# A change to a kernel

A Trainium2 kernel in raw Bass. Each change is traced through the code before it is run; then its result is given, and at the end why.

## The inputs

From the reference program:

~~~python
D_MODEL = 1024
BATCH = 1
SEQ = 512
DEPTH = 1
CHUNK = 64
Q_BLOCK = 128
ROPE_THETA = 10000.0
NORM_EPS = 1e-6
DA_HEADS = 4
DA_QK_DIM = 64
DA_V_DIM = 2 * DA_QK_DIM
DA_WIDTH = DA_HEADS * DA_V_DIM
HG_HEADS = 4
HG_DIM = 128
HG_WIDTH = HG_HEADS * HG_DIM
RW_HEADS = 8
RW_DIM = 64
RW_WIDTH = RW_HEADS * RW_DIM
RW_DECAY_LORA = 64
RW_A_LORA = 64
RW_V_LORA = 32
RW_GATE_LORA = 128
RW_GN_EPS = 64e-5
RW_COLS = (RW_WIDTH, RW_WIDTH, RW_WIDTH, RW_DECAY_LORA, RW_A_LORA, RW_GATE_LORA)
RW_SHIFT_WIDTH = sum(RW_COLS)
RW_SPLIT_IDX = tuple(np.cumsum(RW_COLS)[:-1].tolist())
N_BRANCHES = 3
FFN_HIDDEN = -(-8 * D_MODEL // (3 * 256)) * 256
ADA_WIDTH = 6 * D_MODEL
COL_SIZES = (
    2 * DA_HEADS * DA_QK_DIM, 2 * DA_HEADS * DA_QK_DIM, DA_WIDTH,
    HG_WIDTH, HG_WIDTH, HG_WIDTH, HG_WIDTH,
    RW_SHIFT_WIDTH,
    N_BRANCHES * D_MODEL,
)
IN_COLS = sum(COL_SIZES)
SPLIT_IDX = tuple(np.cumsum(COL_SIZES)[:-1].tolist())
~~~

The reference program's inputs, by name, type and shape:

~~~text
x: float32 [1, 512, 1024]
c: float32 [1, 1024]
positions: int32 [1, 512]
ada_w: float32 [1, 1024, 6144]
ada_b: float32 [1, 6144]
norm_mix_w: float32 [1, 1024]
norm_ffn_w: float32 [1, 1024]
w_in: float32 [1, 1024, 8448]
da_lambda: float32 [1, 4, 64]
da_subln_w: float32 [1, 128]
hg_lb: float32 [1, 512]
hg_norm_w: float32 [1, 128]
rw_mu: float32 [1, 1792]
rw_w0: float32 [1, 512]
rw_w2: float32 [1, 64, 512]
rw_a0: float32 [1, 512]
rw_a2: float32 [1, 64, 512]
rw_g2: float32 [1, 128, 512]
rw_k_k: float32 [1, 512]
rw_k_a: float32 [1, 512]
rw_r_k: float32 [1, 8, 64]
rw_gn_w: float32 [1, 512]
rw_gn_b: float32 [1, 512]
rw_v0: float32 [0, 512]
rw_v1: float32 [0, 512, 32]
rw_v2: float32 [0, 32, 512]
w_branch_a: float32 [1, 512, 1024]
w_branch_b: float32 [1, 512, 1024]
w_branch_c: float32 [1, 512, 1024]
w_out: float32 [1, 1024, 1024]
ffn_w_in: float32 [1, 1024, 5632]
ffn_w_out: float32 [1, 2816, 1024]
final_norm_w: float32 [1024]
~~~

## The kernel

This version passes the check below. Parts that the changes do not touch are left out, as marked.

~~~python
from contextlib import ExitStack
import concourse.bass as bass
from concourse import mybir
# ... lines 4 to 9 stand in the diff
AX_X = mybir.AxisListType.X
P = 128
D = 1024
T = 512
KC = D // P
TB = T // P
FFN = 2816
EPS = 1e-6
GN_EPS = 64e-5
DECAY = 0.6065306597126334
LAM_INIT = 0.2
TWO_PI = 6.283185307179586
TURN = (6.28125, 0.0019350051879882812, 3.0198680e-07)
ROUND = 12582912.0
LEVELS = 7
RW_LEVELS = 6
PAIRS = T // P
DA_Q, DA_K, DA_V, HG_F, HG_I, HG_Q, HG_G, RW_U, GATES = 0, 512, 1024, 1536, 2048, 2560, 3072, 3584, 5376
V_MU, V_W0, V_A0, V_KK, V_KA, V_RK, V_GNW, V_GNB, V_HGN, V_SUB, V_NM, V_NF, V_C, V_ADAB = (
# ... lines 29 to 35 stand in the diff
    + [(("rw sums", n, x_), 4) for n in range(3) for x_ in range(2)]
    + [("rw pro", 4)] + [((what, i), 1) for i in range(1, 4) for what in ("rw first", "rw lev")] + [(("rw lev", 4), 2)]
    + [((what, c), n) for c in range(PAIRS - 1) for what, n in (("rw lo", 2), ("rw mid", 1), ("rw gap", 1), ("rw hi", 2))]
    + [(("rw fin", k), n) for k, n in enumerate((1, 1, 4, 2, 2))]
    + [("rw mean", 4), ("rw bv", 2), ("rw var", 2), ("rw g", 8), ("rw past", 8), ("rw end", 0)],
    [(("hg z", 0), 4), (("hg z", 1), 4)] + [(("hg sc", lev), 2) for lev in range(1, LEVELS + 1)]
    + [("hg past", 4), ("hg left", 2)] + [(("hg tok", c), 2) for c in range(TB)] + [("hg ss", 4), ("hg end", 0)],
    [(("da", t), 4 if t % 8 in (2, 5) else 2) for t in range(4 * TB)] + [(("da", 4 * TB + 1), 4), (("da", 4 * TB + 2), 4)]
    + [("da end", 0)],
]
E_Z, E_HQ, E_HG, E_QK, E_RW, N_EARLY = 0, 4, 8, 12, 32, 52
def e_gates(j):
    return 20 + 6 * j + (8 if j >= 2 else 0)
def early_parts():
    parts = []
    for u in range(N_EARLY):
        if E_RW <= u < E_RW + 8:
            parts += [(u // 2, u, 2 * x_, "rw", x_ == 0, x_ == 1) for x_ in range(2)]
        else:
            parts += [(u // 2, u, 2 * x_, "h", x_ == 0, x_ == 3) for x_ in range(4)]
    return parts
def stretch(place):
    total = 0
    for number, places in enumerate(EARLY):
        end = total + sum(n for _, n in places)
        for name, n in places:
            if name == place:
                return number, total, end
            total += n
    raise KeyError(place)
def panels_before(part):
    parts = early_parts()
    return parts[part][0] if part < len(parts) else N_EARLY // 2
ADA = (0, 4, 1, 5, 2, 6, 3, 7) + tuple(range(12, 20)) + tuple(range(8, 12)) + tuple(range(20, 24))
FFN_LATE = 3
COND = 6
LATE_WITH = (0, 0, 2, 2, 2, 2, 2)
RAW = 3
RING = 2
LOG_AND_EXP = 6
DOWN = 6
BANKS = 8
def panel_stream(w_in, ada_w, wbr, w_out, f_in, f_out):
    def stationary(w, col, kc=KC):
        return w.rearrange("(k p) n -> p k n", p=P)[:, 0:kc, col:col + 256]
    def moving(w, half, col):
        return w.rearrange("(k p) n -> p k n", p=P)[:, 4 * half:4 * half + 4, col:col + 512]
    first = [("first", stationary(ada_w, 256 * n)) for n in ADA[:8]]
    late = [("ada", stationary(ada_w, 256 * n)) for n in ADA[8:]]
    rw = [("w", stationary(w_in, RW_U + 256 * n)) for n in range(7)]
    out = first[:2] + rw[:1] + first[2:4] + rw[1:2] + first[4:]
    for n in range(2, 7):
        out += rw[n:n + 1] + [late.pop(0) for _ in range(LATE_WITH[n])]
    early = [("w", stationary(w_in, base + 256 * n)) for base in (HG_F, HG_Q, HG_G) for n in range(2)]
    early += [("w", stationary(w_in, DA_Q + 256 * n)) for n in range(4)]
    gates = [("w", stationary(w_in, GATES + D * g + 256 * j)) for j in range(4) for g in range(3)]
    early += gates[:6] + [("w", stationary(wbr[2], 256 * j, 4)) for j in range(4)] + gates[6:]
    at_hg, at_da = (panels_before(stretch(place)[1]) for place in ("rw end", "hg end"))
    fin = panels_before(stretch(("rw fin", 2))[1]) + 1
    out += early[:fin + 1] + [late.pop(0) for _ in range(2)] + early[fin + 1:at_hg]
    out += [("w", moving(w_in, half, HG_I)) for half in range(2)]
    out += early[at_hg:at_da]
    out += [("w", moving(w_in, half, DA_V)) for half in range(2)]
    out += early[at_da:]
    out += [("w", stationary(w, 256 * j, 4)) for j in range(4) for w in wbr[:2]]
# ... lines 101 to 134 left out
def bank_plan():
# ... lines 136 to 139 left out
    for q in range(4):
        b.add("row", 2 * q)
        b.add("row", 2 * q + 1)
# ... lines 143 to 253 left out
        b.add("da v", tb, bank=(0, 1, 4, 5)[tb])
    early(2)
    b.rotate(4)
    for t in range(-2, 4 * TB + 3):
        if t >= 6 and t % 4 == 2:
            b.add("da ss", (t - 6) // 4, bank=4)
        if t + 2 < 4 * TB:
            for m in range(2):
                b.add("da s", t + 2, m, bank=(2, 3, 0, 1)[(2 * t + m) % 4])
        if 0 <= t < 4 * TB:
            b.add("da pt", t, bank=4)
    for h in range(4):
        b.add("da o", h, bank=5 + h % 2)
    b.rotate(8)
    for j in range(4):
        for g in range(2):
            for m in range(2):
                b.add("branch", j, g, m)
    for n in range(2):
        for tb in range(TB):
            b.add("out", n, tb)
    for kc in range(KC):
        b.add("h", 1, 0, kc, bank=kc % 7)
    for m in range(2):
        b.add("ffn", 0, 0, m, bank=1 + m)
    for kc in range(KC):
        b.add("h", 1, 1, kc, bank=(3, 4, 5, 6, 7, 0, 3, 4)[kc])
    for j in range(FFN // 256):
        for which in range(2):
            for m in range(2):
                if j or which:
                    b.add("ffn", j, which, m)
            if which == 0 and j >= FFN_LATE:
                late_ada()
    for tb in range(TB):
        for n in range(2):
            b.add("down", tb, n)
    assert not late
    return b
def panel_ends():
    ends = [("bank", ("rw", 2 * n + 1)) for n in range(7)]
    early = [("bank", ("early", 2 * q + 1)) for q in range(N_EARLY // 2)]
    at_hg, at_da = (panels_before(stretch(place)[1]) for place in ("rw end", "hg end"))
    ends += early[:at_hg] + [("panel used", 1), ("bank", ("hg v", TB - 1))]
    ends += early[at_hg:at_da] + [("panel used", 2), ("bank", ("da v", TB - 1))]
    ends += early[at_da:]
    ends += [("bank", ("branch", j, g, 1)) for j in range(4) for g in range(2)]
    ends += [("panel used", 3), ("bank", ("out", 0, TB - 1))] + 2 * [("bank", ("out", 1, TB - 1))]
    for j in range(FFN // 256):
        ends += [("bank", ("ffn", j, which, 1)) for which in range(2)]
    ends += [("down k", 2 * j + 2) for j in range(FFN // 256)]
    return ends
def build(nc, x, ada_w, w_in, wba, wbb, wbc, w_out, f_in, f_out, w2, a2, g2,
          vecs, consts, levels, gate_b, final_w, lam, positions, out):
    panels = panel_stream(w_in, ada_w, (wba, wbb, wbc), w_out, f_in, f_out)
    plan = bank_plan()
    with ExitStack() as ctx:
        def sb(name, shape, dt=F32):
            return ctx.enter_context(nc.sbuf_tensor(name, shape, dt))
        raw = sb("raw", [P, RAW, 2048])
        raw_low = nc.alloc_sbuf_tensor_at("raw_low", [P, RAW, 2048], F32R, offset=nc.sbuf_base - RAW * 2048 * 4)
        whi = sb("whi", [P, RING, 2048], F32R)
        wlo = sb("wlo", [P, RING, 2048], F32R)
        h_place = [nc.sbuf_base]
# ... lines 318 to 324 stand in the diff
        ca = sb("ca", [P, KC])
        small = sb("small", [P, 160])
        ada_cols = sb("ada_cols", [P, 48])
        gmul = sb("gmul", [P, 2, KC])
        gate_row = sb("gate_row", [P, 2, D])
        ada_acc = sb("ada_acc", [P, 2, 2, 256])
        stage = gate_row[:, 1, :].rearrange("p (s t) -> p s t", s=2)
        early_out = nc.dram_tensor("early_out", (N_EARLY, P, T), F32, kind="Internal").ap()
        base = -(-nc.sbuf_base // 64) * 64
        size = (nc.sbuf_usable_end - base) // 64 * 64 - 64
        sb("arena_fence", [P, size // 4 - 16])
        def at(name, kb, shape, dt=F32):
            n = 2 if dt == U8 else 4
            for extent in shape[1:]:
                n *= extent
            assert kb * 1024 + n <= size, (name, kb + n / 1024, size / 1024)
            return nc.alloc_sbuf_tensor_at(name, shape, dt, offset=base + int(kb * 1024))
        x_in = at("x_in", 0, [P, TB, D])
        x_norm = at("x_norm", 16, [P, TB, D])
        h_tmp = at("h_tmp", 32, [P, 2, T])
        ca_wide = at("ca_wide", 44, [P, KC, 32])
        cond = [at(f"cond{n}", 48 + 8 * n, [P, KC, 256]) for n in range(COND)]
        third_hi = at("third_hi", 80, [P, 2048], F32R)
        third_lo = at("third_lo", 88, [P, 2048], F32R)
        lev_f32 = at("lev_f32", 40, [P, 2 * RW_LEVELS + 1, 64])
        oc_hi = at("oc_hi", 0, [P, 4, T], F32R)
        oc_lo = at("oc_lo", 8, [P, 4, T], F32R)
        R = at("R", 16, [P, 4, T])
        K = at("K", 24, [P, 4, T])
        V = at("V", 32, [P, 4, T])
        A = at("A", 40, [P, 4, T])
        B = at("B", 48, [P, 4, T])
        gate_lo = at("gate_lo", 56, [P, T])
        norms = at("norms", 58, [8, T])
        norm_hi = at("norm_hi", 66, [8, T], F32R)
        norm_lo = at("norm_lo", 68, [8, T], F32R)
        bonus_hi = at("bonus_hi", 58, [8, T], F32R)
        bonus_lo = at("bonus_lo", 60, [8, T], F32R)
        select = at("select", 97, [8, T], F32R)
        lora_w = at("lora_w", 60, [P, 2, T])
        lora_in = at("lora_in", 64, [P, T])
        u_prev = at("u_prev", 66, [P, 2, T + 1])
        decay = at("decay", 72, [P, 4, T])
        shifted = at("shifted", 80, [P, 32, 65])
        cum = at("cum", 88.125, [P, 4, T])
        squares = at("squares", 0, [P, 4, T])
        kfac = at("kfac", 8, [P, 4, T])
        restart = at("restart", 8, [P, T])
        AR = at("AR", 0, [P, 4, 8, 2, 64])
        BK = at("BK", 72, [P, 4, 8, 2, 64])
        X = at("X", 16, [P, 8, 64])
        LX = at("LX", 18, [P, 8, 64])
        XT = [at("XT0", 20, [P, 8, 64]), at("XT1", 22, [P, 8, 64])]
        UV = [[at(f"UV{p}{ab}", 24 + 4 * p + 2 * ab, [P, T]) for ab in range(2)] for p in range(2)]
        SC = [[at(f"SC{p}{ab}", 40 + 8 * p + 4 * ab, [P, 8, P]) for ab in range(2)] for p in range(2)]
        KBtok = [at(f"KBtok{ab}", 88.25 + 2 * ab, [P, T]) for ab in range(2)]
        rhs_u = at("rhs_u", 92.25, [P, 2, 256])
        M = at("M", 94.25, [P, 4, 64])
        epi = at("epi", 48, [P, 4, T])
        epi2 = at("epi2", 72, [P, 4, T])
        ob_hi = at("ob_hi", 16, [P, 4, T], F32R)
        ob_lo = at("ob_lo", 24, [P, 4, T], F32R)
        Z = at("Z", 40, [P, 4, T])
        Hb = at("Hb", 24, [P, 4, T])
# ... lines 389 to 415 left out
        sg += [nc.alloc_sbuf_tensor_at(f"sg{2 + n}", [P, 3, 2, T], F32, offset=place)[:, :, :, :] for n, place in enumerate(h_place)]
        br = [at("br0", 12, [P, 2, T])[:, :, :], at("br1", 72, [P, 2, T])[:, :, :]]
        br += [nc.alloc_sbuf_tensor_at(f"br{2 + n}", [P, 2, T], F32, offset=place + 12 * 1024)[:, :, :]
# ... lines 419 to 540 left out
        s_x_in = [sem(f"x_in{tb}") for tb in range(TB)]
        s_x1_ready = sem("x1_ready")
        s_x2_ready = sem("x2_ready")
        s_y_ready = sem("y_ready")
        counts = {}
        def up(semaphore):
            counts[semaphore.name] = counts.get(semaphore.name, 0) + 1
            return counts[semaphore.name]
        def bank_of(*use):
            return psum[plan.of[use][0]]
        def full(*use):
            bank, k = plan.of[use]
            return bank_full[bank], k + 1
        def free_sem(*use):
            return bank_free[plan.of[use][0]]
        def freed(*use):
            bank, k = plan.of[use]
            return bank_free[bank], k + 1
        weights = [n for n, (kind, _) in enumerate(panels) if kind == "w"]
        ends = panel_ends()
        assert len(ends) == len(weights)
        first_at = [i for i, (kind, _) in enumerate(panels) if kind == "first"]
        streamed = [i for i, (kind, _) in enumerate(panels) if kind != "first"]
        def taken_by(i):
            return streamed.index(i) + 1
        def raw_place(i):
            return streamed.index(i) % RAW, streamed.index(i) // RAW + 1
        slots, freed_by = panel_slots()
        last_hi, last_lo = (tile[:, 0:4, :].rearrange("p k t -> p (k t)") for tile in (hhi, hlo))
        in_place = own_panel()
        hi_slots = [whi[:, 0, :], whi[:, 1, :], spare_hi[:, :], last_hi, third_hi[:, :], up_hi[:, :]]
        lo_slots = [wlo[:, 0, :], wlo[:, 1, :], spare_lo[:, :], last_lo, third_lo[:, :], raw_low[:, raw_place(weights[in_place])[0], :]]
        def cond_released(eng, f):
            eng.wait_ge(*full("row", f))
        def slot_released(eng, m):
            kind, what = ends[m]
            if kind == "bank":
                eng.wait_ge(*full(*what))
            else:
                eng.wait_ge({"panel used": s_panel_used, "down k": s_down_k}[kind], what)
        def ada_slot(n):
            return ADA.index(n) % 2
        def loaded(eng, n):
            if n in first_at:
                f = first_at.index(n)
                eng.wait_ge(s_cond_in[f], 16)
                return cond[f % COND][:, :, :].rearrange("p k n -> p (k n)")
            place, uses = raw_place(n)
            eng.wait_ge(raw_loaded[place], 16 * uses)
            a, cols = panels[n][1].shape[1:]
            return raw[:, place, 0:a * cols]
        def spilled(u):
            return s_spilled[u % 2], 16 * (u // 2 + 1)
        def split_by(place):
            number, part, end_ = stretch(place)
            return 8 + 2 * number + min(panels_before(part) + 1, panels_before(end_))
        def bcast(ap, *shape):
            return ap.to_broadcast(list(shape))
        def second_ring(n):
            return h_tmp2[:, n % 2, 256 * (n // KC):256 * (n // KC) + 256]
        def second_half(tile, n):
            return tile[:, n % KC, 256 * (n // KC):256 * (n // KC) + 256]
        def second_by_act(n):
            return n % 2 == 0 if n >= KC else n % 3 == 0
        def blocks(tile):
            return tile[:, :, :].rearrange("p a (b t) -> p (a b) t", t=P)
        ident = cst[:, C_ID:C_ID + P]
        ones = cst[:, C_ONES:C_ONES + P]
        pair_ones = cst[:, C_BLK:C_BLK + P]
        SS_HALF = 92
        SS, RSTD, OM_MU, OM_KA, BLAST, HLAST, MX, RS, LR, NLAM, SUBW, NB, SUM, FAC = (
            0, 4, 8, 22, 42, 74, 90, 96, 98, 100, 101, 104, 110, 116)
        def col(k, n=1):
            return small[:, k:k + n]
        def blk16(k):
            return small[:, k:k + 16]
        HALF = (slice(0, 64), slice(64, 128))
        def chunks(tile):
            return tile[:, :, :].rearrange("p a (c t) -> p (a c) t", t=64)
        O = AR[:, :, :, :, :].rearrange("p a c w t -> p (a c) w t")[:, :, 0, :]
        def o_rows(hl):
            return O[:, 8 * hl:8 * hl + 8, :]
        def halves(tile, s):
            return tile[:, :, :].rearrange("p a (n s) -> p (a n) s", s=2 * s)
        def by_chunk(ap):
            return ap.rearrange("p (c t) -> p c t", t=64)
        block = ctx.enter_context(nc.Block())
        @block.sync
        def _(sp):
            sp.dma_start(vrow[:, :], vecs).then_inc(s_vectors_in, 16)
            sp.dma_start(cst[:, 0:N_FIRST], consts[:, 0:N_FIRST]).then_inc(s_constants_in, 16)
            for tb in range(TB):
                sp.dma_start(x_in[:, tb, :], x[tb * P:tb * P + P, :]).then_inc(s_x_in[tb], 16)
            for n, (kind, src) in enumerate(panels):
                if kind == "first":
                    f = first_at.index(n)
                    if f >= COND:
                        cond_released(sp, f - COND)
                    sp.dma_start(cond[f % COND][:, :, :], src).then_inc(s_cond_in[f], 16)
                    continue
                place = raw_place(n)[0]
                if taken_by(n) > RAW:
                    sp.wait_ge(s_panel_taken, taken_by(n) - RAW)
                if taken_by(n) - RAW == taken_by(weights[in_place]):
                    slot_released(sp, in_place)
                a, cols = src.shape[1:]
                dst = raw[:, place, 0:a * cols].rearrange("p (a n) -> p a n", a=a)
                sp.dma_start(dst, src).then_inc(raw_loaded[place], 16)
            for tb in range(TB):
                for n in range(2):
                    cols_ = slice(n * T, n * T + T)
                    sp.wait_ge(s_y_ready, 2 * tb + n + 1)
                    sp.dma_start(out[tb * P:tb * P + P, cols_], y[:, tb, cols_]).then_inc(s_stored, 16)
            sp.wait_ge(s_stored, 16 * 2 * TB)
        @block.gpsimd
        def _(pool):
            pool.wait_ge(*full("row", 7))
            pool.dma_start(cst[:, N_FIRST:NCONST], consts[:, N_FIRST:NCONST]).then_inc(s_constants_late, 16)
            pool.dma_start(lev_f32[:, :, :], levels.rearrange("p (l c) -> p l c", c=64)).then_inc(s_masks_in, 16)
            def gate_bias(g):
                pool.dma_start(gate_row[:, g, :], gate_b[3 * D * g + 2 * D:3 * D * g + 3 * D].rearrange(
                    "(a n) -> a n", a=1).to_broadcast([P, D])).then_inc(s_gate_bias_in, 16)
            gate_bias(0)
            pool.dma_start(lora_w[0:64, 0, :], w2).then_inc(s_lora_in, 16)
            pool.dma_start(lora_w[64:128, 0, :], a2).then_inc(s_lora_in, 16)
            pool.dma_start(lora_w[:, 1, :], g2).then_inc(s_lora_in, 16)
            pool.wait_ge(s_masks_in, 16)
            nc.gpsimd.tensor_copy(lev64[:, :, :], lev_f32[:, :, :]).then_inc(s_masks, 1)
            pool.wait_ge(s_masks, up(s_masks))
            pool.wait_ge(s_constants_late, 16)
            nc.gpsimd.tensor_copy(select[:, :], cst[0:8, C_SELT:C_SELT + T]).then_inc(s_rw_select, 1)
            pool.wait_ge(s_rw_select, up(s_rw_select))
            pool.wait_ge(s_rw_state, 1)
            pool.dma_start(pos_i[:, :], positions.rearrange("(a n) -> a n", a=1).to_broadcast([P, T])
# ... lines 675 to 718 left out
        def _(act):
# ... lines 720 to 751 left out
            def norm_root(k, tb, src, dst):
# ... lines 753 to 758 left out
                do(col(RSTD + tb), col(SS + tb), ACT.Sqrt, scale=1.0 / D, bias=cst[:, C_EPS:C_EPS + 1])\
# ... lines 760 to 768 left out
            def row(f):
                act.wait_ge(*full("row", f))
                if f >= 2:
                    act.wait_ge(*full("ada", ADA[f - 2]))
                do(ada_acc[:, f % 2, 0, :], bank_of("row", f)[:, 0:256], ACT.Copy).then_inc(free_sem("row", f), 1)
                act.wait_ge(*freed("row", f))
# ... lines 775 to 811 left out
            row(0)
            row(1)
# ... lines 814 to 817 left out
            row(2)
            row(3)
# ... lines 820 to 823 left out
            row(4)
            row(5)
            first_h(4)
            first_h(5)
            row(6)
            row(7)
# ... lines 830 to 976 left out
            for c in range(4):
                act.wait_ge(*full("rw var", c))
                ps = bank_of("rw var", c)
                do(epi[:, c, :], ps[:, :], ACT.Ln, scale=1.0 / 64, bias=cst[:, C_GEPS:C_GEPS + 1])\
# ... lines 981 to 1037 left out
            for ab, rows in enumerate(HALF):
                do(ST[rows, :, :, 64 * ab:64 * ab + 64], near[rows, :, :, :], ACT.Copy).then_inc(s_hg_near, 1)
                act.wait_ge(s_hg_near, up(s_hg_near))
            do(ST[HALF[1], :, :, 0:64].rearrange("p c h t -> p (c h) t"),
               bcast(cst[HALF[1], C_ONES:C_ONES + 64].unsqueeze(1), 64, 16, 64), ACT.Copy, scale=0.0).then_inc(s_hg_near, 1)
# ... lines 1043 to 1072 left out
            for h in range(4):
                act.wait_ge(*full("hg ss", h))
                ps = bank_of("hg ss", h)
                do(Z[:, h, :], ps[:, :], ACT.Ln, scale=1.0 / P, bias=cst[:, C_EPS:C_EPS + 1])\
# ... lines 1077 to 1094 left out
            for t_ in range(4 * TB + 5):
# ... lines 1096 to 1125 left out
                elif h >= 0 and t_ % 4 == 2:
                    act.wait_ge(*full("da ss", h))
                    ps = bank_of("da ss", h)
                    do(att2[:, :], ps[:, :], ACT.Ln, scale=1.0 / P, bias=cst[:, C_EPS:C_EPS + 1])\
# ... lines 1130 to 1193 left out
            for tb in range(TB):
                half_squares(tb, 0)
                do(col(SS_HALF), col(SS + tb), ACT.Identity, scale=1.0 / D, bias=cst[:, C_EPS:C_EPS + 1])\
# ... lines 1197 to 1203 left out
        def _(dve):
# ... lines 1205 to 1231 left out
            def ada_out(n):
# ... lines 1233 to 1235 left out
                if section in (2, 5):
                    dve.wait_ge(s_gate_bias_in, 16 * (1 + section // 3))
                    row = gate_row[:, section // 3, (n % 4) * 256:(n % 4) * 256 + 256]
                    tt(row, ps[:, 0:256], row, ALU.add).then_inc(free_sem("ada", n), 1)
# ... lines 1240 to 1447 left out
            def lmask(i, upper, rows=slice(0, P)):
                return bcast(lev64[rows, 2 * i + upper, :].unsqueeze(1), rows.stop - rows.start, 8, 64)
            def angles(x_):
                dst = ang[:, x_, :]
                if x_:
# ... lines 1453 to 1455 left out
                    ts(ang[:, 2, :], ang[:, 2, :], cst[:, C_FREQ:C_FREQ + 1], ALU.mult).then_inc(s_dve_step, 1)
# ... lines 1457 to 1474 left out
            id8 = bcast(cst[:, C_ID64:C_ID64 + 64].unsqueeze(1), P, 8, 64)
            fac = col(FAC, 32).rearrange("p (a c) -> p a c", c=8)
            def begin_inverse(n):
                v.tensor_copy(XT[n % 2][:, :, :], id8).then_inc(s_dve_step, 1)
                dve.wait_ge(s_dve_step, up(s_dve_step))
                for ab in range(2):
                    for g in range(2):
                        dve.wait_ge(*full("rw sc", n, ab, g))
                        ps = bank_of("rw sc", n, ab, g)
                        mask = cst[:, C_MASK + P * ab:C_MASK + P * ab + P]
# ... lines 1485 to 1630 left out
            def gather(lev, row):
                mask = bcast(lev64[:, row, :].unsqueeze(1), P, 8, 64)
# ... lines 1633 to 1850 left out
        def _(pe):
# ... lines 1852 to 1863 left out
            def end(instruction, *use):
                instruction.then_inc(bank_full[plan.of[use][0]], 1)
            def mm(out_, lhsT, rhs, start=True, stop=True):
                return t.matmul(out_, lhsT, rhs, start=start, stop=stop, skip_group_check=True)
# ... lines 1868 to 1872 left out
            def split3(ps, w, x_, first, last):
                mm(ps, w[0], x_[0], first, False)
                mm(ps, w[0], x_[1], False, False)
                return mm(ps, w[1], x_[0], False, last)
# ... lines 1877 to 1904 left out
            def ada(n):
                if n < 8:
                    pe.wait_ge(*freed("row", ADA.index(n)))
# ... lines 1908 to 1912 left out
                if n // 4 in (2, 5):
                    for x_ in range(2):
                        last = mm(ps[:, 0:256], ones, acc[:, x_, :], x_ == 0, x_ == 1)
                else:
                    for m in range(2):
                        for x_ in range(parts):
                            last = mm(ps[:, m:m + 1], acc[:, x_, P * m:P * m + P], ones[:, 0:1], x_ == 0, x_ == parts - 1)
# ... lines 1920 to 1959 left out
            end(t.transpose(ps[:, 0:NVEC], vrow[:, :], cst[0:NVEC, C_ID:C_ID + NVEC]), "vectors")
            def row(f):
                src = loaded(pe, first_at[f]).rearrange("p (k n) -> p k n", k=KC)
                ps = begin("row", f)
                for k in range(KC):
                    rows = slice(32 * (k % 4), 32 * (k % 4) + 32)
                    last = mm(ps[rows, 0:256], ca_wide[:, k, :], src[:, k, :], k < 4, k >= KC - 4)
                end(last, "row", f)
# ... lines 1968 to 1982 left out
            def constants_alone(count):
                for _ in range(count):
                    mm(units[0][0][:, 0:256], ident, cst[:, 0:256])
            constants_alone(16)
            pe.wait_ge(s_ca_wide, 1)
            row(0)
            transposes((0, 1))
            row(1)
# ... lines 1991 to 1993 left out
            row(2)
            first = [first_half(0)]
            unit_part(first[0], 0, units[0], (0,))
            row(3)
# ... lines 1998 to 2004 left out
            row(4)
            row(5)
# ... lines 2007 to 2013 left out
            row(6)
            row(7)
# ... lines 2016 to 2032 left out
            for c in range(4):
                ps = begin("rw w", c)
                end(mm(ps[:, :], lora_w[0:64, 0, c * P:c * P + P], lora_in[0:64, :]), "rw w", c)
                ps = begin("rw a", c)
                end(mm(ps[:, :], lora_w[64:128, 0, c * P:c * P + P], lora_in[64:128, :]), "rw a", c)
# ... lines 2038 to 2040 left out
            for c in range(4):
                last = mm(ps[0:8, :], cst[:, C_SEL + 8 * c:C_SEL + 8 * c + 8], squares[:, c, :], c == 0, c == 3)
# ... lines 2043 to 2047 left out
            for c in range(4):
                ps = begin("rw kn", c)
                mm(ps[:, :], select[:, P * c:P * c + P], norm_hi[:, :], True, False)
                end(mm(ps[:, :], select[:, P * c:P * c + P], norm_lo[:, :], False, True), "rw kn", c)
# ... lines 2052 to 2055 left out
            for c in range(4):
                last = mm(ps[0:8, :], cst[:, C_SEL + 8 * c:C_SEL + 8 * c + 8], decay[:, c, :], c == 0, c == 3)
# ... lines 2058 to 2069 left out
            def start_inverse(n):
                for ab in range(2):
                    ps = [begin("rw sc", n, ab, g) for g in range(2)]
                    for hl in range(4):
                        for g in range(2):
                            last = mm(ps[g][:, P * hl:P * hl + P], rows64(BK, g, hl, 2 * n + ab), rows64(AR, g, hl, 2 * n + ab))
                            if hl == 3:
                                end(last, "rw sc", n, ab, g)
            def level_t(n, i):
# ... lines 2079 to 2083 left out
                for head in range(8):
                    for ab in range(2):
                        new = HALF[1 - ab]
                        last = mm(ps[new, 64 * head:64 * head + 64], SC[n % 2][ab][new, head, 0:64], X[new, head, :])
                end(last, "rw t", n, i)
            def level_p(n, i):
# ... lines 2090 to 2092 left out
                if i < RW_LEVELS - 1:
                    ps = begin("rw p", n, i)
                    for head in range(8):
                        for new in HALF:
                            last = mm(ps[new, 64 * head:64 * head + 64], XT[n % 2][new, head, :], LX[new, head, :])
# ... lines 2098 to 2100 left out
                for head in range(8):
                    for new in HALF:
                        last = mm(ps[new, 64 * head:64 * head + 64], LX[new, head, :], XT[n % 2][new, head, :])
# ... lines 2104 to 2112 left out
            def read_values(c, ab):
# ... lines 2114 to 2119 left out
                for g in range(2):
                    for hl in range(4):
                        mm(ps[g][new, 64 * hl:64 * hl + 64], sc[:, 4 * g + hl, 0:64], uv[:, head_cols(hl, g)], hl == 0, False)
            def read_state(c, ab):
# ... lines 2124 to 2126 left out
                for hl in range(4):
                    for g in range(2):
                        last = mm(ps[g][new, 64 * hl:64 * hl + 64], AR[HALF[g], hl, 2 * c + ab, 0, :], M[HALF[g], hl, :], False, True)
# ... lines 2130 to 2133 left out
            def out_state(c, ab):
                ps = bank_of("rw o", c) if ab else begin("rw o", c)
                for hl in range(4):
                    for g in range(2):
                        mm(ps[HALF[g], out_cols(hl, ab)], M[HALF[g], hl, :], AR[HALF[g], hl, 2 * c + ab, 1, :],
                           ab == 0 and hl == 0, False)
            def out_chunk(c, ab):
                ps = bank_of("rw o", c)
                for hl in range(4):
                    for g in range(2):
                        last = mm(ps[HALF[g], out_cols(hl, ab)], UV[c % 2][ab][:, head_cols(hl, g)],
# ... lines 2145 to 2147 left out
            def new_values(c, ab):
# ... lines 2149 to 2153 left out
                for g in range(2):
                    for hl in range(4):
                        last = mm(ps[new, head_cols(hl, g)], XT[c % 2][new, 4 * g + hl, :], rhs_u[new, g, 64 * hl:64 * hl + 64])
                end(last, "rw u", c, ab)
            def write_state(c, ab):
# ... lines 2159 to 2161 left out
                for hl in range(4):
                    for g in range(2):
                        last = mm(ps[HALF[g], 64 * hl:64 * hl + 64], KBtok[ab][:, head_cols(hl, g)], UV[c % 2][ab][:, head_cols(hl, g)])
# ... lines 2165 to 2233 left out
            for c in range(4):
                ps = begin("rw mean", c)
                end(mm(by_chunk(ps[:, :]), pair_ones, o_rows(c)), "rw mean", c)
            early("rw bv")
            for c in range(4):
                ps = begin("rw bv", c)
                mm(ps[:, :], select[:, P * c:P * c + P], bonus_hi[:, :], True, False)
                end(mm(ps[:, :], select[:, P * c:P * c + P], bonus_lo[:, :], False, True), "rw bv", c)
            early("rw var")
            pe.wait_ge(s_rw_sq, 1)
            for c in range(4):
                ps = begin("rw var", c)
                end(mm(ps[:, :], pair_ones, epi[:, c, :]), "rw var", c)
            pe.wait_ge(s_rw_lora, 2)
            for c in range(4):
                ps = begin("rw g", c)
                end(mm(ps[:, :], lora_w[:, 1, c * P:c * P + P], gate_lo[:, :]), "rw g", c)
# ... lines 2251 to 2255 left out
            for lev in range(LEVELS):
# ... lines 2257 to 2262 left out
                        pe.wait_ge(s_hg_e_rel, 2 * lev - 1)
                else:
                    pe.wait_ge(s_hq_in, 16)
                q, k_ = q_lev if lev else Hq, k_lev if lev > 1 else Hk
                for half in range(2):
                    ps = begin("hg sc", lev, half)
                    for c in range(2):
                        for h in range(4):
                            for ab, rows in enumerate(HALF):
                                toks = slice((4 * half + 2 * c + ab) * 64, (4 * half + 2 * c + ab) * 64 + 64)
                                last = mm(ps[rows, 256 * c + 64 * h:256 * c + 64 * h + 64], k_[:, h, toks], q[:, h, toks])
                    end(last, "hg sc", lev, half)
            early(("hg sc", LEVELS))
            pe.wait_ge(s_hg_lev, LEVELS)
            pe.wait_ge(s_hg_e_rel, 2 * LEVELS - 1)
            for half in range(2):
                ps = begin("hg x", half)
                for c in range(2):
                    for h in range(4):
                        t0 = (2 * half + c) * P
                        last = mm(ps[HALF[0], 256 * c + 64 * h:256 * c + 64 * h + 64], k_lev[:, h, t0:t0 + 64],
                                  q_lev[:, h, t0 + 64:t0 + P])
                end(last, "hg x", half)
            early("hg past")
            early("hg left")
            pe.wait_ge(s_hg_e_left, 4 * (TB - 1))
            for c in range(TB - 1):
                ps = begin("hg tok", c)
                for h in range(4):
                    last = t.transpose(ps[:, h * P:h * P + P], Hk[:, h, c * P:c * P + P], ident)
                end(last, "hg tok", c)
            early(("hg tok", 0))
            for c in range(TB - 1):
                pe.wait_ge(*freed("hg tok", c))
                ps = begin("hg s", c)
                for h in range(4):
                    last = mm(ps[:, h * P:h * P + P], k_tok[:, c, h * P:h * P + P], Hv[:, c, h * P:h * P + P])
                end(last, "hg s", c)
            early(("hg tok", 1))
            pe.wait_ge(s_hg_near, 3)
            for half in range(2):
                pe.wait_ge(*freed("hg x", half))
            pe.wait_ge(s_hg_q_b, 1)
            for c in range(TB):
                if c == 2:
                    early(("hg tok", 2))
                if c:
                    pe.wait_ge(*freed("hg s", c - 1))
                ps = begin("hg o", c)
                for h in range(4):
                    o, v_ = ps[:, h * P:h * P + P], Hv[:, c, h * P:h * P + P]
                    last = mm(o, v_, ST[:, c, h, :], True, c == 0)
                    if c:
                        last = mm(o, Hs[:, c, h, :], Hq[:, h, c * P:c * P + P], False, True)
                end(last, "hg o", c)
            early(("hg tok", 3))
            early("hg ss")
            pe.wait_ge(s_hg_sq, 1)
            for h in range(4):
                ps = begin("hg ss", h)
                end(mm(ps[:, :], ones, k_lev[:, h, :]), "hg ss", h)
            def scores(t_):
                h, i = divmod(t_, TB)
                n = (i + 1) * P
                ps = [begin("da s", t_, m) for m in range(2)]
# ... lines 2328 to 2335 stand in the diff
                    scores(0)
            moving_units(h_in, [("da v", tb) for tb in range(TB)], past_block=first_scores)
            scores(1)
            for t_ in range(4 * TB + 3):
                if t_ >= 6 and t_ % 4 == 2:
                    pe.wait_ge(s_da_sq, (t_ - 6) // 4 + 1)
                    ps = begin("da ss", (t_ - 6) // 4)
                    end(mm(ps[:, :], ones, att2[:, :]), "da ss", (t_ - 6) // 4)
                if t_ + 2 < 4 * TB:
                    scores(t_ + 2)
                if ("da", t_) in dict(EARLY[2]):
                    early(("da", t_))
                if 1 <= t_ <= 4 * TB:
                    h, i = divmod(t_ - 1, TB)
                    pe.wait_ge(*freed("da pt", t_ - 1))
                    if i == 0:
                        po = begin("da o", h)
                    for j in range(i + 1):
                        last = mm(po[:, i * P:i * P + P], v_tok[:, j, h * P:h * P + P],
                                  probT[(t_ - 1) % 2][:, j * P:j * P + P], j == 0, j == i)
                    if i == TB - 1:
                        end(last, "da o", h)
                if t_ < 4 * TB:
                    pe.wait_ge(s_da_p, t_ + 1)
                    ps = begin("da pt", t_)
                    for j in range(t_ % TB + 1):
                        last = t.transpose(ps[:, j * P:j * P + P], prob[:, t_ % 3, 0, j * P:j * P + P], ident)
                    end(last, "da pt", t_)
            pe.wait_ge(s_da_lo, 4)
            for j in range(4):
                for g, source in enumerate(((oa_hi, oa_lo), (ob_hi, ob_lo))):
                    slot = next_panel()
                    for m in range(2):
                        stationary_unit(slot, m, source, 4, "branch", j, g, m)
            tiles = [begin("out", 0, tb) for tb in range(TB)]
            for half in range(2):
                slot = next_panel()
                for tb, ps in enumerate(tiles):
                    for k in range(4):
                        kk, cols_, toks = 4 * half + k, slice(T * k, T * k + T), slice(tb * P, tb * P + P)
                        if tb == 0:
                            pe.wait_ge(s_merged, kk + 1)
                        last = split3(ps[:, :], (mg_hi[:, kk, toks], mg_lo[:, kk, toks]),
                                      (hi_slots[slot][:, cols_], lo_slots[slot][:, cols_]), kk == 0, kk == KC - 1)
                    if half:
                        end(last, "out", 0, tb)
                if not half:
                    last.then_inc(s_panel_used, 1)
            out_slots = [next_panel(), next_panel()]
            for tb in range(TB):
                if tb == 3:
                    second_transposes(0, range(6))
                ps = begin("out", 1, tb)
                for kk in range(KC):
                    slot, cols_, toks = out_slots[kk // 4], slice(T * (kk % 4), T * (kk % 4) + T), slice(tb * P, tb * P + P)
                    last = split3(ps[:, :], (mg_hi[:, kk, toks], mg_lo[:, kk, toks]),
                                  (hi_slots[slot][:, cols_], lo_slots[slot][:, cols_]), kk == 0, kk == KC - 1)
                end(last, "out", 1, tb)
            second_transposes(0, range(6, 8))
            slot = next_panel()
            first = [begin("ffn", 0, 0, m) for m in range(2)]
            def first_units(q, kcs):
                toks = slice(256 * q, 256 * q + 256)
                for kc in kcs:
                    pe.wait_ge(s_h_lo, 8 + 8 * q + kc + 1)
                    for m, ps in enumerate(first):
                        at_ = slice(256 * kc + P * m, 256 * kc + P * m + P)
                        last = split3(ps[:, toks], (hi_slots[slot][:, at_], lo_slots[slot][:, at_]),
                                      (hhi[:, kc, toks], hlo[:, kc, toks]), kc == 0, kc == KC - 1)
                        if q and kc == KC - 1:
                            end(last, "ffn", 0, 0, m)
            first_units(0, range(6))
            second_transposes(1, range(6))
            first_units(0, range(6, KC))
            first_units(1, range(2))
            second_transposes(1, range(6, 8))
            first_units(1, range(2, KC))
            for j in range(FFN // 256):
                for which in range(2):
                    if j or which:
                        slot = next_panel()
                        for m in range(2):
                            stationary_unit(slot, m, h_in, KC, "ffn", j, which, m)
                    if which == 0 and FFN_LATE <= j < FFN_LATE + 4:
                        late_ada()
            tiles = [[begin("down", tb, n) for n in range(2)] for tb in range(TB)]
            def down(slot, kk, tb, n):
                toks, col0 = slice(tb * P, tb * P + P), D * (kk % 2) + T * n
                return split3(tiles[tb][n][:, :], (d_hi[:, kk % DOWN, toks], d_lo[:, kk % DOWN, toks]),
                              (hi_slots[slot][:, col0:col0 + T], lo_slots[slot][:, col0:col0 + T]), kk == 0, kk == FFN // P - 1)
            for kk in range(FFN // P - 4):
                if kk % 2 == 0:
                    slot = next_panel()
                pe.wait_ge(s_d_lo, kk + 1)
                for tb in range(TB):
                    for n in range(2):
                        last = down(slot, kk, tb, n)
                last.then_inc(s_down_k, 1)
            last_slots = [next_panel(), next_panel()]
            pe.wait_ge(s_d_lo, FFN // P)
            for tb in range(TB):
                for n in range(2):
                    for kk in range(FFN // P - 4, FFN // P):
                        last = down(last_slots[(kk - (FFN // P - 4)) // 2], kk, tb, n)
                    end(last, "down", tb, n)
def constants():
    import numpy as np
    c = np.zeros((P, NCONST), np.float32)
    i = np.arange(P)
    c[:, C_ID:C_ID + P] = np.eye(P)
    c[:, C_ONES:C_ONES + P] = 1.0
    c[:, C_BLK:C_BLK + P] = i[:, None] // 64 == i[None, :] // 64
    j = np.arange(64)
    strict, incl = j[:, None] < j[None, :], j[:, None] <= j[None, :]
    k_part, b_part = np.hstack([strict, incl]), np.hstack([-1.0 * strict, incl])
# ... lines 2451 to 2459 stand in the diff
    for b in range(4):
        c[:, C_SEL + 8 * b + 2 * b] = i < 64
        c[:, C_SEL + 8 * b + 2 * b + 1] = i >= 64
        c[2 * b, C_SELT + P * b:C_SELT + P * b + 64] = 1.0
        c[2 * b + 1, C_SELT + P * b + 64:C_SELT + P * b + P] = 1.0
    lev = np.zeros((P, 2 * RW_LEVELS + 1, 64), np.float32)
    i64 = i % 64
    for n in range(RW_LEVELS):
        s = 1 << n
        same = i64[:, None] // (2 * s) == j[None, :] // (2 * s)
        lev[:, 2 * n, :] = same & (i64[:, None] % (2 * s) >= s) & (j[None, :] % (2 * s) < s)
        lev[:, 2 * n + 1, :] = same & (i64[:, None] % (2 * s) < s) & (j[None, :] % (2 * s) >= s)
    lev[:, 2 * RW_LEVELS, :] = i64[:, None] == j[None, :]
    return c, lev.reshape(P, -1)
def kernel(**inputs):
    import numpy as np
    import concourse.bacc as bacc
    from concourse.bass_utils import run_bass_kernel_spmd
    a = {k: np.ascontiguousarray(v) for k, v in inputs.items()}
    names = ("rw_mu", "rw_w0", "rw_a0", "rw_k_k", "rw_k_a", "rw_r_k", "rw_gn_w", "rw_gn_b",
             "hg_norm_w", "da_subln_w", "norm_mix_w", "norm_ffn_w", "c", "ada_b")
    vecs = np.concatenate([a[n].reshape(-1, P) for n in names])
    consts, levels = constants()
    arrays = {
        "x": a["x"][0], "ada_w": a["ada_w"][0], "w_in": a["w_in"][0],
        "w_a": a["w_branch_a"][0], "w_b": a["w_branch_b"][0], "w_c": a["w_branch_c"][0],
        "w_out": a["w_out"][0], "f_in": a["ffn_w_in"][0], "f_out": a["ffn_w_out"][0],
        "w2": a["rw_w2"][0], "a2": a["rw_a2"][0], "g2": a["rw_g2"][0],
        "vecs": vecs, "consts": consts, "levels": levels,
        "gate_b": a["ada_b"][0], "final_w": a["final_norm_w"], "lam": a["da_lambda"].reshape(-1),
        "positions": a["positions"][0],
    }
    nc = bacc.Bacc("TRN2", target_bir_lowering=False, num_devices=1)
    aps = [nc.dram_tensor(f"in_{k}", v.shape, mybir.dt.from_np(v.dtype), kind="ExternalInput").ap()
           for k, v in arrays.items()]
    aps.append(nc.dram_tensor("out_x", (T, D), F32, kind="ExternalOutput").ap())
    build(nc, *aps)
    r = run_bass_kernel_spmd(nc, [{f"in_{k}": v for k, v in arrays.items()}], core_ids=[0])
    return r.results[0]["out_x"].reshape(1, T, D)
~~~

## The check

Each version is built for the chip and then run in the instruction-level simulator with its race detector on. The run must end, and the outputs must be finite and agree with the reference within bounds. A version can fail by a data race, a semaphore race, a deadlock, NaN or inf, wrong values, a read of memory that it has not written, or a refusal by the build. The simulator fills memory that was never written with NaN and refuses most reads of bytes that still belong to an earlier tile.

## Change 1, to the kernel above

~~~diff
--- before.py
+++ after.py
@@ -4,6 +4,7 @@
 F32 = mybir.dt.float32
 F32R = mybir.dt.float32r
 U8 = mybir.dt.uint8
+BF16 = mybir.dt.bfloat16
 I32 = mybir.dt.int32
 ALU = mybir.AluOpType
 ACT = mybir.ActivationFunctionType
@@ -29,7 +30,7 @@
     0, 14, 18, 22, 26, 30, 34, 38, 42, 43, 44, 52, 60, 68)
 NVEC = 116
 C_ID, C_ONES, C_FREQ, C_EPS, C_GEPS, C_HPI, N_FIRST = 0, 128, 256, 257, 258, 259, 260
-C_BLK, C_MASK, C_MA, C_MB, C_ID64, C_SEL, C_SELT = 260, 388, 644, 772, 900, 964, 996
+C_BLK, C_MASK, C_MA, C_MB, C_ID64, C_SEL, C_SELT = 260, 388, 644, 708, 772, 836, 868
 NCONST = C_SELT + 512
 EARLY = [
     [("rw lora", 4), ("rw kk", 4)] + [(("rw kn", x_), 4) for x_ in range(2)]
@@ -318,7 +319,9 @@
         hhi = sb("hhi", [P, KC, T], F32R)
         h_place.append(nc.sbuf_base)
         hlo = sb("hlo", [P, KC, T], F32R)
+        cst_place = nc.sbuf_base
         cst = sb("cst", [P, NCONST])
+        causal = nc.alloc_sbuf_tensor_at("causal", [P, 2, P], BF16, offset=cst_place + 4 * C_MA)
         lev64 = sb("lev64", [P, 2 * RW_LEVELS + 1, 64], U8)
         vrow = sb("vrow", [NVEC, P])
         vc = sb("vc", [P, NVEC])
@@ -2328,8 +2331,7 @@
                 for m, rows in enumerate(HALF):
                     mm(ps[m][:, 0:n], qk[rows, 0, h, i * P:i * P + P], qk[rows, 1, h, 0:n], True, False)
                 for m, rows in enumerate(HALF):
-                    end(mm(ps[m][:, n - P:n], cst[rows, C_MA:C_MA + P], cst[rows, C_MB:C_MB + P], False, True),
-                        "da s", t_, m)
+                    end(mm(ps[m][:, n - P:n], causal[rows, 0, :], causal[rows, 1, :], False, True), "da s", t_, m)
             def first_scores(tb):
                 if tb == 2:
                     pe.wait_ge(s_roped, 2)
@@ -2451,9 +2453,11 @@
     c[:, C_MASK:C_MASK + P] = np.vstack([k_part, b_part])
     c[:, C_MASK + P:C_MASK + 2 * P] = np.vstack([b_part, k_part])
     c[:, C_ID64:C_ID64 + 64] = np.vstack([np.eye(64), np.eye(64)])
+    ONE, FAR = 0x3F803F80, 0xF180F180
+    bits = c.view(np.uint32)
     for row in (0, 64):
-        c[row, C_MA:C_MA + 64] = 1.0
-        c[row, C_MB + 64:C_MB + P] = -2.0 ** 100
+        bits[row, C_MA:C_MA + 32] = ONE
+        bits[row, C_MB + 32:C_MB + 64] = FAR
     c[:, C_FREQ] = np.float32(10000.0) ** (-(2 * (i % 32)).astype(np.float32) / np.float32(64))
     c[i % 64 < 32, C_FREQ] *= -1.0
     c[:, C_EPS], c[:, C_GEPS], c[:, C_HPI] = EPS, GN_EPS, TWO_PI / 4
~~~

### Trace

1. The diff, hunk by hunk.
   - Header: adds the name `BF16`.
   - Constants: `C_MA` stays 644. `C_MB` goes 772 to 708, `C_ID64` 900 to 772, `C_SEL` 964 to 836 and `C_SELT` 996 to 868. `NCONST` becomes 1380.
   - Buffers: records `cst_place` before `cst`, and lays `causal`, `[P, 2, P]` bf16, at `cst_place + 4 * C_MA`.
   - TensorE: the mask matmul in `scores` takes bf16 operands from `causal`. Banks, the `end` increment and shapes are untouched.
   - `constants()`: writes 32-bit words through a uint32 view in place of the fp32 values 1.0 and -2^100.

2. Does the new column map overlap itself?
   - `C_MASK` is 388 and two blocks of 128 are written, so it ends at 644, which is `C_MA`.
   - `C_MA` has 64 columns to 708, and `C_MB` has 64 to 772.
   - `C_ID64` has 64 columns to 836.
   - `C_SEL` gets 4 blocks of 8, to 868.
   - `C_SELT` gets 512 columns: at b = 3 its last write ends at 868 + 384 + 128 = 1380 = `NCONST`.
   - The map is tight, with no overlap.
   - The printed readers use names: `id8` reads 64 columns at `C_ID64`, the norm sums read `C_SEL + 8 * c`, and `select` copies `C_SELT:C_SELT + T`. All of them move with the map.

3. Does `causal` land on the right bytes?
   - It is 2 * 128 * 2 = 512 bytes per partition, which is 128 fp32 columns: 644 to 772.
   - `causal[:, 0, :]` is bytes 0 to 256, columns 644 to 708. `causal[:, 1, :]` is columns 708 to 772, so it starts at `C_MB`.
   - `cst_place` is right only if `cst` really starts at the `sbuf_base` read one line earlier.
   - The preceding tile `hlo` is 8 * 512 * 4 = 16384 bytes per partition, and the ring tiles and `raw` are also multiples of 8192, so padding between tiles has nothing to add here. `h_place` records the start of `hhi` and `hlo` in the same manner.
   - The offset 2576 is a multiple of 16 though not of 32. The Trainium skill's SBUF page asks an operand to start at a multiple of its element size, 2 bytes for bf16, and this satisfies it.

4. Could the placed tensor disturb the allocator, so that `lev64` falls inside `cst`?
   - `raw_low` is placed by `alloc_sbuf_tensor_at` between two `sb` calls, but it ends exactly at `sbuf_base`, so it does not separate the two possibilities.
   - The arena gives better evidence. `sb("arena_fence", ...)` reserves the region explicitly, and `at` then places many tensors inside it at descending and repeated offsets (`x_in` at 0 KiB after none, `oc_hi` at 0 KiB again). Such a call is an overlay at a given address.
   - Nothing printed makes it move the base. The remaining doubt is builder behaviour that the lines do not show.

5. Are the bit patterns the intended values?
   - bf16 1.0 is 0x3F80, so `ONE` holds two of them.
   - For -2^100 the exponent field is 127 + 100 = 227 = 0xE3, and sign 1, exponent 11100011, mantissa 0 give 0xF180. `FAR` holds two.
   - Both halves of each word are equal, so the order of the halves within the word does not matter.
   - `bits[row, C_MA:C_MA + 32]` fills bf16 elements 0 to 63 of row 0 and row 64. `bits[row, C_MB + 32:C_MB + 64]` fills elements 64 to 127 of the second plane.
   - Before, the 1.0s were elements 0 to 63 and the -2^100s elements 64 to 127. The geometry is the same.
   - Read as fp32 the words are finite, so the DMA carries neither NaN nor inf. `c` is a fresh contiguous array, so the view writes into it. Later assignments in `constants()` touch other columns.

6. Is the matmul legal, and does it give the same sum?
   - For m = 0, rows 0:64, `lhsT` is [64, 128] and `rhs` is [64, 128], both bf16 in SBUF. For m = 1 both start at partition 64.
   - Only row 0 or row 64 is nonzero, so out[i, j] = -2^100 for i < 64 and j >= 64, else 0. Both factors are powers of two, exact in bf16.
   - At t_ = 0, n = 128 and the output is columns 0:128. At t_ = 5, i = 1, n = 256 and it is 128:256. At t_ = 15, n = 512 and it is 384:512. All stay inside one bank.
   - The preceding matmul with `True, False` writes 0:n, so its `has_written` bits are set over n-P:n, and the mask matmul with `False, True` adds. The PSUM page makes the add depend on those bits, and the output is still fp32.
   - Changing operand dtype between members of the group alters no flag. The unmasked scores receive +0, and the masked ones become about -2^100 as before.

7. Who writes the bytes of `causal` before its first read?
   - GpSimd issues `cst[:, N_FIRST:NCONST]` with `s_constants_late`. Columns 260 to 1380 cover 644 to 772 on all 128 partitions, the zero rows included, so no NaN fill remains.
   - TensorE's own wait for that semaphore is in lines left out. Still, TensorE reads columns from the same DMA earlier: `C_SEL` in the norm sums and `pair_ones` at 260 in "rw mean".
   - There is also a partly printed chain. GpSimd waits for `s_constants_late` at 16 before copying `select`, and "rw kn" uses `select` together with norms, well before any "da s".
   - The wait guarding those reads covers the whole DMA, hence the alias as well. No later printed line writes `cst`.

8. Did the removed matmul carry any wait or increment?
   - The `end(..., "da s", t_, m)` is kept, once per m, so `bank_full` counts are unchanged. m = 0 and m = 1 keep their own banks. No wait was on the removed lines.

9. Space and moved addresses.
   - `cst` shrinks from 6032 to 5520 bytes, so `base` falls and `size` grows by about 512.
   - Arena offsets are relative to `base`, which is still rounded to 64, and the `at` assertions only gain room.

10. Weighing.
   - No fault was found. The riskiest new access is the bf16 read of `causal` over fp32-written bytes. It is closed by the DMA `cst[:, N_FIRST:NCONST]` and by the word layout of steps 3 and 5.
   - What remains is whether the builder accepts the placement inside a live tensor at a 16-byte offset. The forecast is a pass.

Verdict before the run: it passes the check (chance of passing: 87 in 100).

### Result

The version was refused by the build.

~~~text
AssertionError: SBUF tensor causal_50 offset=109200 not aligned to 32
  line 2500, in kernel: build(nc, *aps)
  line 324, in build: causal = nc.alloc_sbuf_tensor_at("causal", [P, 2, P], BF16, offset=cst_place + 4 * C_MA)
~~~

## Trying a fix

The message refuses `causal` because its offset 109200 is not a multiple of 32. That offset is `cst_place + 4 * C_MA`. With `C_MA` at 644 the second term is 2576, so `cst_place` is 106624, which is 3332 * 32. The remainder of 16 comes from `C_MA` alone. The column was harmless while `cst` was only sliced; the added `alloc_sbuf_tensor_at` line makes it a placement address. Step 3 noticed the 16-byte offset but tested it only against the operand rule, and step 10 left the builder's answer open. A repair needs `C_MA` at a multiple of 8 columns, with `C_MB` still 64 columns later. Moving `C_MA` to 648 and every later column by 4 supplies both. Rounding the offset alone would part the overlay from its words.

~~~diff
--- before.py
+++ after.py
@@ -31,5 +31,5 @@
 NVEC = 116
 C_ID, C_ONES, C_FREQ, C_EPS, C_GEPS, C_HPI, N_FIRST = 0, 128, 256, 257, 258, 259, 260
-C_BLK, C_MASK, C_MA, C_MB, C_ID64, C_SEL, C_SELT = 260, 388, 644, 708, 772, 836, 868
+C_BLK, C_MASK, C_MA, C_MB, C_ID64, C_SEL, C_SELT = 260, 388, 648, 712, 776, 840, 872
 NCONST = C_SELT + 512
 EARLY = [
~~~

The offset becomes 106624 + 2592 = 109216, which is 3413 * 32. The constants and their named readers move together, and the four gap columns are zeros that the same DMA writes. `NCONST` becomes 1384, still below the original 1508, so space is safe. What remains is a second fault that the refusal hid: the builder or race detector may object to the bf16 overlay or to the mixed accumulation group. A pass is likely. Chance of passing: 88 in 100.

The patched version read memory that it had not written, or went out of bounds.

~~~text
RuntimeError: Attempt to read data for sbuf tensor causal_50 (id: 13) accessed memory that's potentially conflicting with
  - cst (line 313, 
~~~

### A second try, on top of the first

The first cause held: the alignment refusal is gone, and a second fault that it hid now shows. The message, cut after "line 313,", says that a read through `causal_50` meets memory belonging to `cst`. GpSimd's DMA writes those columns through `cst`, and no instruction writes through `causal`, while `scores` reads only through `causal`. The added `alloc_sbuf_tensor_at` line thus laid a second tensor over live bytes; it gave no view of them. Alignment cannot cure that. A repair must give `causal` its own bytes, its own write, and an order before TensorE's read. GpSimd already waits for `s_constants_late`, so it can zero the tile and cast the two nonzero halves there. `cst` then holds them as fp32 in the same 64 + 64 columns.

~~~diff
--- before.py
+++ after.py
@@ -31,5 +31,5 @@
 NVEC = 116
 C_ID, C_ONES, C_FREQ, C_EPS, C_GEPS, C_HPI, N_FIRST = 0, 128, 256, 257, 258, 259, 260
-C_BLK, C_MASK, C_MA, C_MB, C_ID64, C_SEL, C_SELT = 260, 388, 648, 712, 776, 840, 872
+C_BLK, C_MASK, C_MA, C_MB, C_ID64, C_SEL, C_SELT = 260, 388, 644, 708, 772, 836, 868
 NCONST = C_SELT + 512
 EARLY = [
@@ -320,7 +320,6 @@
         h_place.append(nc.sbuf_base)
         hlo = sb("hlo", [P, KC, T], F32R)
-        cst_place = nc.sbuf_base
         cst = sb("cst", [P, NCONST])
-        causal = nc.alloc_sbuf_tensor_at("causal", [P, 2, P], BF16, offset=cst_place + 4 * C_MA)
+        causal = sb("causal", [P, 2, P], BF16)
         lev64 = sb("lev64", [P, 2 * RW_LEVELS + 1, 64], U8)
         vrow = sb("vrow", [NVEC, P])
@@ -671,5 +670,11 @@
             nc.gpsimd.tensor_copy(lev64[:, :, :], lev_f32[:, :, :]).then_inc(s_masks, 1)
             pool.wait_ge(s_masks, up(s_masks))
+            nc.gpsimd.memset(causal[:, :, :], 0.0).then_inc(s_masks, 1)
+            pool.wait_ge(s_masks, up(s_masks))
             pool.wait_ge(s_constants_late, 16)
+            nc.gpsimd.tensor_copy(causal[:, 0, 0:64], cst[:, C_MA:C_MA + 64]).then_inc(s_masks, 1)
+            pool.wait_ge(s_masks, up(s_masks))
+            nc.gpsimd.tensor_copy(causal[:, 1, 64:P], cst[:, C_MB:C_MB + 64]).then_inc(s_masks, 1)
+            pool.wait_ge(s_masks, up(s_masks))
             nc.gpsimd.tensor_copy(select[:, :], cst[0:8, C_SELT:C_SELT + T]).then_inc(s_rw_select, 1)
             pool.wait_ge(s_rw_select, up(s_rw_select))
@@ -2328,4 +2333,5 @@
                 h, i = divmod(t_, TB)
                 n = (i + 1) * P
+                pe.wait_ge(s_masks, 4)
                 ps = [begin("da s", t_, m) for m in range(2)]
                 for m, rows in enumerate(HALF):
@@ -2454,9 +2460,7 @@
     c[:, C_MASK + P:C_MASK + 2 * P] = np.vstack([b_part, k_part])
     c[:, C_ID64:C_ID64 + 64] = np.vstack([np.eye(64), np.eye(64)])
-    ONE, FAR = 0x3F803F80, 0xF180F180
-    bits = c.view(np.uint32)
     for row in (0, 64):
-        bits[row, C_MA:C_MA + 32] = ONE
-        bits[row, C_MB + 32:C_MB + 64] = FAR
+        c[row, C_MA:C_MA + 64] = 1.0
+        c[row, C_MB:C_MB + 64] = -2.0 ** 100
     c[:, C_FREQ] = np.float32(10000.0) ** (-(2 * (i % 32)).astype(np.float32) / np.float32(64))
     c[i % 64 < 32, C_FREQ] *= -1.0
~~~

`causal` is now written over all 256 elements and read after `s_masks` reaches 4, by a chain GpSimd completes without TensorE's later work. The three new increments follow the counted first one, so existing waits for 1 stay safe. Space is 5520 + 512 = 6032 bytes, as originally. Both values are exact in bf16. Left-out uses of `s_masks` and the mixed fp32 and bf16 group are the remaining risks, both small. Chance of passing: 86 in 100.

The patched version passed the check.

The run confirms that a separately written `causal` passes; the patched version was not run on a chip. The patch cures both faults for the check and keeps the bf16 operands and narrower constants. It gives up the overlay and the 512 saved bytes. The first try's "A repair needs `C_MA` at a multiple of 8 columns" holds only while `causal` is placed at that column: the patch that passed has `C_MA` back at 644. "A repair must give `causal` its own bytes" is too strong: reading through a view of `cst` also meets the rule. The wait between the two copies is more order than their disjoint halves need, and no run tested it alone.

## Why change 1 failed

Two rules decide the case. The first is the builder's: for an SBUF tensor placed as `causal` is here, the byte offset must be a multiple of 32. It is stricter than the operand rule on the Trainium skill's SBUF page, which asks only for a multiple of the element size.

The second is the simulator's: bytes written through one tensor still belong to it, so most reads through another tensor laid over them, the mask matmul's included, are refused, even where the address and the bits are right. A reader such as this matmul has to go through the tensor that was written, or its own tensor has to be written first. Before the change both rules were met, because the mask matmul sliced `cst`, the tensor that GpSimd's DMA wrote.

The first try met the first rule and exposed the second. The last patch allocates `causal` without an explicit offset and fills it through its own name.

On a chip. The build refuses this version, so no program exists and nothing reaches a chip.

The trace in hindsight. Step 3 went wrong. It computed the remainder correctly, "The offset 2576 is a multiple of 16 though not of 32", then closed it with the SBUF page's element-size rule. That rule governs where an operand may start; it was taken to govern where a tensor may be placed as well. Step 10 returned to "a 16-byte offset" only as a remaining doubt.

The printed code hinted at the coarser grain. `base` is rounded to 64, and even the odd-looking arena places are multiples of 32: 88.125 KiB is 90240 = 32 * 2820, and 88.25 KiB is 90368 = 32 * 2824.

Step 7 held the second fault. It followed the DMA into `cst` and concluded that the wait covers "hence the alias as well". The wait orders the bytes in time, but it does not make them belong to `causal`, and no line wrote through that name. Step 10 then called the read "closed". The check's own text, a refused "read of bytes that still belong to an earlier tile", was the line to test it against.

Step 9 recounts the saving correctly. The patched version spends it on a separate `causal`, so the total is again 6032 bytes, while the narrower columns stay.

To carry over. When a change places an SBUF tensor by explicit byte offset as `causal` is here, check that the whole offset is a multiple of 32, the builder's rule for such placements, and not only of the element size. Where it lies over another tensor, check also that the bytes are written through the same tensor that reads them: an overlay is a second tensor, not a view.
